# A change to a kernel

A Trainium2 kernel in raw Bass. Each change is traced through the code before it is run; then its result is given, and at the end why.

## The inputs

From the reference program:

~~~python
D_MODEL = 2048
BATCH = 1
SEQ = 256
DEPTH = 1
CHUNK = 64
HEAD_DIM = 128
SWA_Q_HEADS = 8
SWA_KV_HEADS = 2
WINDOW = 128
WINDOW_CHUNKS = WINDOW // CHUNK
SB_HEADS = 8
SB_BLOCK = 128
DN_HEADS = 8
DN_CONV = 4
SWA_Q_W = SWA_Q_HEADS * HEAD_DIM
SWA_KV_W = SWA_KV_HEADS * HEAD_DIM
SB_W = SB_HEADS * HEAD_DIM
DN_W = DN_HEADS * HEAD_DIM
IN_WIDTHS = (SWA_Q_W, SWA_KV_W, SWA_KV_W,
             SB_W, SB_W, SB_W,
             3 * DN_W, DN_HEADS, DN_HEADS, DN_W,
             D_MODEL, D_MODEL, D_MODEL)
N_IN = sum(IN_WIDTHS)
N_GROUPS = 4
EXPERTS_PER_GROUP = 8
N_EXPERTS = N_GROUPS * EXPERTS_PER_GROUP
TOP_K = 2
D_EXPERT = 512
MOE_BLOCK = 128
PLE_DIM = 256
kernel_name = "hybrid_swa_stickbreak_gdn_hiermoe"
~~~

The reference program's inputs, by name, type and shape:

~~~text
x: float32 [1, 256, 2048]
p: float32 [1, 1, 256, 256]
mix_norm: float32 [1, 2048]
w_in: float32 [1, 2048, 14864]
swa_q_norm: float32 [1, 128]
swa_k_norm: float32 [1, 128]
swa_sinks: float32 [1, 8]
sb_q_norm: float32 [1, 128]
sb_k_norm: float32 [1, 128]
dn_conv: float32 [1, 4, 3072]
dn_a_log: float32 [1, 8]
dn_dt_bias: float32 [1, 8]
dn_out_norm: float32 [1, 128]
w_branch_a: float32 [1, 1024, 2048]
w_branch_b: float32 [1, 1024, 2048]
w_branch_c: float32 [1, 1024, 2048]
w_out: float32 [1, 2048, 2048]
ffn_norm: float32 [1, 2048]
w_group: float32 [1, 2048, 4]
b_group: float32 [1, 4]
w_router: float32 [1, 2048, 32]
b_router: float32 [1, 32]
w_e_gate: float32 [1, 32, 2048, 512]
w_e_up: float32 [1, 32, 2048, 512]
w_e_down: float32 [1, 32, 512, 2048]
ple_norm: float32 [1, 2048]
w_ple_gate: float32 [1, 2048, 2048]
w_ple_proj: float32 [1, 256, 2048]
~~~

## The kernel

This version passes the check below. Parts that the changes do not touch are left out, as marked.

~~~python
import concourse.bass as bass
from concourse import mybir
from contextlib import ExitStack
F32 = mybir.dt.float32
F32R = mybir.dt.float32r
I32 = mybir.dt.int32
ALU = mybir.AluOpType
ACT = mybir.ActivationFunctionType
AX = mybir.AxisListType
ds = bass.ds
P = 128
D = 2048
KT = D // P
S = 256
TT = S // P
CH = 64
NCH = S // CH
NH = 8
# ... lines 19 to 21 left out
GATE = 8720
N_IN = GATE + 3 * D
NE, NG, EPG = 32, 4, 8
# ... lines 25 to 28 left out
HS = P ** -0.5
EPS = 1e-6
BIG = 1e30
F_NGC, F_BETA, F_BEG, F_KD, F_SINK, F_EGL, F_CONV = 0, 2, 4, 6, 8, 9, 13
NF = 25
# ... lines 34 to 39 stand in the diff
    ctx = ExitStack()
    with ctx:
        def sb(name, shape, dt=F32):
            return ctx.enter_context(nc.sbuf_tensor(name, shape, dt))
        sems = {}
        base = {name: (group, i) for group, names in (
            ("pool_step", ("iota", "ident", "consts")),
            ("pe_step", ("rows_bc", "abT", "ab_tok", "ksw_ss", "vT", "gc", "logits", "counts", "slots", "pT_mm")),
            ("act_step", ("x_rms", "abT_sb", "ksw_sq", "ksw_rt", "v_raw", "vt_sw", "ab_sp", "gc_exp", "egl", "x1_rms", "gexps",
                          "x3_rms")),
            ("dve_step", ("eps", "rb", "kT_sw", "ab_v", "g", "gc_sb", "maxes", "chosen", "windows", "jobs", "sel",
# ... lines 51 to 64 stand in the diff
                sems[name] = ctx.enter_context(nc.semaphore(name))
            return sems[name]
        def event(name, n):
            name, before = base.get(name, (name, 0))
            return sem(name), n + before
        ring_at = -(-nc.sbuf_base // 32) * 32
        ring = sb("ring", [P, 24576])
        x_tok_at = -(-nc.sbuf_base // 32) * 32
        x_tok = sb("x_tok", [P, TT, D])
        xnT_at = -(-nc.sbuf_base // 32) * 32
        xnT = sb("xnT", [P, KT, S])
        mo_at = -(-nc.sbuf_base // 32) * 32
# ... lines 77 to 83 stand in the diff
        nBb = hp[:, 2048:4096].rearrange("p (h s) -> p h s", h=NH)
        slot = [ring[:, 2048 * s:2048 * s + 2048].rearrange("p (t n) -> p t n", t=KT) for s in range(8)]
        arenas = [[ring, 16384, 24576], [mo, 0, 4096]]
        def tmp(n):
            for a in arenas:
# ... lines 89 to 94 left out
        za, sp, am, smx, pT = (tmp(384) for _ in range(5))
# ... lines 96 to 107 left out
        sm = sb("sm", [P, 16])
        head = sb("head", [P, NF, NH])
# ... lines 110 to 117 left out
        ident, ones, nones, negL, upper, capdn, nmask, cumc, sufc = (
            sb(n, [P, P]) for n in ("ident", "ones", "nones", "negL", "upper", "capdn", "nmask", "cumc", "sufc"))
# ... lines 120 to 133 left out
        tail = mo[:, KT * (NSLOT + WIN):10240]
# ... lines 135 to 138 left out
        ysb = raw_dn[:, :, :].rearrange("p a b -> p (a b)")[:, 0:512]
        pple = xnT[:, :, :].rearrange("p t s -> p (t s)").rearrange("p (t n) -> p t n", t=TT)
        h_tok = hp[:, :].rearrange("p (t k c) -> p t k c", t=TT, k=KT)
        x_n = hp[:, :].rearrange("p (t n) -> p t n", t=TT)
# ... lines 143 to 149 stand in the diff
        wl = [nc.alloc_sbuf_tensor_at(f"wl{p}", [P, KT, P], F32R, offset=ring_at + 8192 * p) for p in range(PAIRS)]
        h_hi = nc.alloc_sbuf_tensor_at("h_hi", [P, TT, KT, P], F32R, offset=xnT_at)
        h_lo = nc.alloc_sbuf_tensor_at("h_lo", [P, TT, KT, P], F32R, offset=hp_at)
        sel = nc.alloc_sbuf_tensor_at("sel", [P, TT, NSLOT], F32R, offset=mo_at + 4 * KT * (NSLOT + WIN))
        x3h = nc.alloc_sbuf_tensor_at("x3h", [P, KT, S], F32R, offset=mo_at + 4 * 4096)
        x3l = nc.alloc_sbuf_tensor_at("x3l", [P, KT, S], F32R, offset=hp_at)
# ... lines 156 to 169 stand in the diff
        bank = [ctx.enter_context(nc.psum_tensor(f"bank{i}", [P, 512], F32)) for i in range(8)]
        ab_psum = bank[6][:, 64:96].rearrange("p (t n) -> p t n", t=TT)
        w_in_v = w_in.rearrange("a (t p) n -> p (a t) n", p=P)
        w_br_v = [w.rearrange("a (t p) n -> p (a t) n", p=P) for w in (w_branch_a, w_branch_b, w_branch_c)]
        w_out_v = w_out.rearrange("a (t p) n -> p (a t) n", p=P)
# ... lines 175 to 185 left out
        def _(sp):
            sp.dma_start(x_tok[:], x.rearrange("a (t p) n -> p (a t) n", p=P)).then_inc(sem("x_in"), 16)
            sp.dma_start(ng[:], mix_norm.rearrange("a (t p) -> p (a t)", p=P)).then_inc(sem("ng_in"), 16)
            for s, c in enumerate((SWK, SWK + P)):
                sp.dma_start(slot[s], w_in_v[:, :, c:c + P]).then_inc(sem(f"full{s}"), 16)
            small = [(abw[:], w_in_v[:, :, DNAB:DNAB + 16]),
# ... lines 192 to 203 left out
            for i, (to, of) in enumerate(small):
                sp.dma_start(to, of).then_inc(sem("small_in"), 16)
            assert len(small) == SMALL
            for s, c in enumerate((SWV, SWV + P)):
                sp.dma_start(slot[2 + s], w_in_v[:, :, c:c + P]).then_inc(sem(f"full{2 + s}"), 16)
            for s in range(8):
                sp.wait_ge(*event("tile_mm", s + 1))
                sp.dma_start(slot[s % PAIRS], w_in_v[:, :, ds(tile_cols(s, 0), P)]).then_inc(sem(f"full{s % PAIRS}"), 16)
            with sp.Fori(1, NH) as h:
                for s in range(8):
# ... lines 214 to 249 stand in the diff
                sp.dma_start(pin[:, j, :], p.rearrange("l a (t p) n -> p (l a t) n", p=P)[:, j, :]).then_inc(sem("p_in"), 16)
            sp.dma_start(wpp[:], wpp_v).then_inc(sem("p_in"), 16)
            with sp.Fori(1, NE) as e:
                for i in range(6):
# ... lines 254 to 261 left out
            for j in range(NPL):
                for t in range(TT):
                    sp.wait_ge(*event("result", 2 * j + t + 1))
                    sp.dma_start(out_v[:, t, j * PN:j * PN + PN], x_tok[:, t, j * PN:j * PN + PN])\
# ... lines 266 to 268 left out
        def _(pool):
            sel_ = pool.affine_select
            pool.iota(ioi, pattern=[[1, NSLOT + WIN]], base=0, channel_multiplier=0)
            pool.memset(ident[:], 0.0)
# ... lines 273 to 277 left out
            pool.drain()
            pool.tensor_copy(iota[:], ioi).then_inc(sem("iota"), 1)
            sel_(out=ident[:], in_=ident[:], compare_op=ALU.not_equal, fill=1.0, base=0, pattern=[[-1, P]],
                 channel_multiplier=1).then_inc(sem("ident"), 1)
            sel_(out=negL[:], in_=nones[:], compare_op=ALU.is_ge, fill=0.0, base=0, pattern=[[-1, P]], channel_multiplier=1)
            sel_(out=upper[:], in_=ones[:], compare_op=ALU.is_gt, fill=0.0, base=0, pattern=[[1, P]], channel_multiplier=-1)
            for b in (0, 2):
                sel_(out=capsb[:, b, :], in_=capsb[:, b, :], compare_op=ALU.is_gt, fill=-BIG, base=0,
                     pattern=[[1, P]], channel_multiplier=-1)
            sel_(out=capdn[:], in_=capdn[:], compare_op=ALU.is_ge, fill=-BIG, base=0, pattern=[[1, P]], channel_multiplier=-1)
            sel_(out=nmask[:], in_=nones[:], compare_op=ALU.is_gt, fill=0.0, base=0, pattern=[[1, P]], channel_multiplier=-1)
            sel_(out=cumc[:], in_=ones[:], compare_op=ALU.is_ge, fill=0.0, base=0, pattern=[[1, P]], channel_multiplier=-1)
            sel_(out=sufc[:], in_=ones[:], compare_op=ALU.is_gt, fill=0.0, base=0, pattern=[[-1, P]], channel_multiplier=1)
            pool.drain()
# ... lines 292 to 294 left out
            pool.drain()
            pool.memset(sufc[CH:P, 0:CH], 0.0)
            pool.memset(masksw[CH:P, 1, CH:P], -BIG)
            pool.drain()
            pool.memset(masksw[0:CH, 0, CH:P], -BIG)
            pool.memset(masksw[0:CH, 2, CH:P], -BIG)
            pool.drain()
            pool.memset(masksw[:, 1, 0:CH], -BIG)
            pool.tensor_scalar(desc[:, 0:NG], iota[:, 0:NG], -1.0, float(NG), ALU.mult, ALU.add)
            pool.tensor_scalar(desc[:, NG:NG + NE], iota[:, 0:NE], -1.0, float(NE), ALU.mult, ALU.add)
            pool.tensor_scalar(thr[:], iota[0:NE, 0:8], float(WIN), float(WIN), ALU.mult, ALU.add)
            pool.drain().then_inc(sem("consts"), 1)
            def lo(p, t):
                pool.wait_ge(*event("w_hi", t + 1))
                pool.tensor_tensor(wl[p][:], slot[p], wh[p][:], ALU.subtract).then_inc(sem("w_lo"), 1)
            lo(0, 0)
            for i in range(8):
                t, k = i // 4, 4 * (i % 4)
                pool.wait_ge(*event("x_hi", i + 1))
                pool.tensor_tensor(xl[:, k:k + 4, t * P:t * P + P], xnT[:, k:k + 4, t * P:t * P + P],
                                   xh[:, k:k + 4, t * P:t * P + P], ALU.subtract).then_inc(sem("x_lo"), 1)
            lo(1, 1)
            pool.wait_ge(*event("small_in", 16 * SMALL))
            pool.tensor_copy(abh[:], abw)
            pool.drain()
            pool.tensor_tensor(abl[:], abw, abh[:], ALU.subtract).then_inc(sem("ab_parts"), 1)
            lo(2, 2)
            lo(3, 3)
            for s in range(8):
                lo(s % PAIRS, PRO + s)
# ... lines 325 to 336 stand in the diff
                    .then_inc(sem("h_lo"), 1)
            def ple_lo(j):
                pool.wait_ge(*event("p_hi", j + 1))
                pool.tensor_tensor(pll[j % 4][:], pl_slot[j % 4], plh[j % 2][:], ALU.subtract).then_inc(sem("p_lo"), 1)
            ple_lo(0)
            ple_lo(1)
            for i in range(8):
                t, k = i // 4, 4 * (i % 4)
                pool.wait_ge(*event("x3_hi", i + 1))
                pool.tensor_tensor(x3l[:, k:k + 4, t * P:t * P + P], x3T[:, k:k + 4, t * P:t * P + P],
                                   x3h[:, k:k + 4, t * P:t * P + P], ALU.subtract).then_inc(sem("x3_lo"), 1)
# ... lines 348 to 350 left out
        def _(pe):
            mm = pe.matmul
            pe.wait_ge(*event("ident", 1))
            def transposes(src, ready, evac, base):
                for i in range(8):
                    t, k = i // 4, 4 * (i % 4)
                    if i % 4 == 0:
                        pe.wait_ge(*event(ready, base // 4 + t + 1))
                    if i >= 4:
                        pe.wait_ge(*event(evac, base + i - 3))
                    for j in range(4):
                        m = pe.transpose(bank[2 + i % 4][:, j * P:j * P + P], src(t, k + j), ident[:])
                    m.then_inc(sem(evac + "_in"), 1)
            transposes(lambda t, k: x_n[:, t, k * P:k * P + P], "x_n", "xnT", 0)
            def tile(to, p, t, part=0, parts=1):
                steps = [(wh[p], x_, k) for k in range(KT) for x_ in (xh, xl)] + [(wl[p], xh, k) for k in range(KT)]
                n = len(steps) // parts
                if part == 0:
                    pe.wait_ge(*event("w_hi", t + 1))
                for i in range(part * n, part * n + n):
                    w_, x_, k = steps[i]
                    if i == 2 * KT:
                        pe.wait_ge(*event("w_lo", t + 1))
                    m = mm(to, w_[:, k, :], x_[:, k, :], start=(i == 0), stop=(i == len(steps) - 1))
                return m
            pe.wait_ge(*event("x_lo", 8))
            for g in range(2):
                tile(bank[0][:, g * S:g * S + S], g, g).then_inc(sem("tile_mm"), 1)
# ... lines 379 to 382 left out
            for i, (w_, x_) in enumerate(((abh, xh), (abh, xl), (abl, xh))):
# ... lines 384 to 391 left out
            for g in range(2):
                tile(bank[1][:, g * S:g * S + S], 2 + g, 2 + g).then_inc(sem("tile_mm"), 1)
# ... lines 394 to 408 left out
            def dense(h, q):
                s = q // 4
                if q % 4 == 0 and not (isinstance(h, int) and 8 * h + s < 2):
                    pe.wait_ge(*event("raw", 8 * h + s - 1))
                m = tile(bank[s % 2][:, 0:S], s % PAIRS, 8 * h + s + PRO, q % 4, 4)
                if q % 4 == 3:
                    m.then_inc(sem("tile_mm"), 1)
            def mix(m, n, dense):
# ... lines 417 to 505 left out
                for c in range(NCH):
                    t, r0 = c // 2, CH * (c % 2)
                    r = slice(r0, r0 + CH)
                    cc = slice(c * CH, c * CH + CH)
# ... lines 510 to 530 left out
                pe.wait_ge(*event("dn_osq", n))
                mm(bank[2][:, 0:S], ones[:], sq_dn[:, 0:S], start=True, stop=True).then_inc(sem("dn_oss"), 1)
            pe.wait_ge(*event("kT_sw", 1))
            pe.wait_ge(*event("v_raw", 1))
            for q in range(32):
# ... lines 536 to 578 stand in the diff
                for k in range(KT):
                    m = mm(bank[6][:, t * 36:t * 36 + 36], xnT[:, k, t * P:t * P + P], wr[:, k, :],
                           start=(k == 0), stop=(k == KT - 1))
            m.then_inc(sem("logits"), 1)
            pe.wait_ge(*event("chosen", 1))
# ... lines 584 to 595 left out
            mm(bank[2][:, 64:96], nwb, ident[0:NE, 0:NE], start=True, stop=True).then_inc(sem("slots"), 1)
# ... lines 597 to 612 left out
            def window(v, full, last):
                pe.wait_ge(*event("xw", v))
                pe.wait_ge(*event("hidden", v))
                for i, b in ((0, 0), (1, 0), (2, 1), (3, 1)):
                    pe.wait_ge(*event(f"mfull{i}", full))
                    for k in range(8):
                        for j in range(4):
# ... lines 620 to 622 left out
                            if last and i == 2 and k == 0 and j == 0:
# ... lines 624 to 637 left out
                pe.transpose(bank[2][:, S:S + P], hh, ident[:]).then_inc(sem("hT_mm"), 1)
                pe.wait_ge(*event("hidT", v))
                for i in range(2):
                    pe.wait_ge(*event(f"mfull{4 + i}", full))
# ... lines 642 to 650 left out
            def expert(e, e1):
                more = pe.value_load(jobs[0:1, 0, ds(e, 1)], min_val=0, max_val=7)
# ... lines 653 to 660 left out
            more = pe.value_load(jobs[0:1, 0, NE - 1:NE], min_val=0, max_val=7)
            w0 = pe.value_load(jobs[0:1, 1, NE - 1:NE], min_val=0, max_val=64)
            for t in range(TT):
                combine(w0 + more + 2, t).then_inc(sem("c_mm"), 1)
# ... lines 665 to 680 left out
            for i in range(NPL * TT):
                j, t = i // TT, i % TT
                b, rows_ = bank[4 + (i + 2) % 4][:, 0:PN], slice(t * P, t * P + P)
                if t == 0:
                    pe.wait_ge(*event("p_hi", j + 1))
# ... lines 686 to 691 left out
                if t == 0:
                    pe.wait_ge(*event("p_lo", j + 1))
# ... lines 694 to 703 left out
        def _(act):
            def f(out, in_, func, **kw):
                return act.activation(out, in_, func, **kw)
            def load_exp_ln():
                act.add_instruction(mybir.InstLoadActFuncSet(act_func_set_id=EXP_LN_SET, name=nc.get_next_instruction_name(),
                                                             engine=mybir.EngineType.Activation))
            def inverse_root(to, of, scale):
                f(to, of, ACT.Ln, scale=scale, bias=epsb[:, 0:1])
                act.drain()
                return f(to, to, ACT.Exp, scale=-0.5)
            load_exp_ln()
            def mean_squares(ready):
                for t in range(TT):
                    f(dump, x_tok[:, t, :], ACT.Square, accum_out=rs2[:, t:t + 1])
                    act.drain()
                inverse_root(rs2[:, 4:6], rs2[:, 0:2], 1.0 / D).then_inc(sem(ready), 1)
            act.wait_ge(*event("x_in", 16))
            act.wait_ge(*event("eps", 1))
            mean_squares("x_rms")
            def hi(h, s):
                p, before = s % PAIRS, 0 if isinstance(h, int) and h < 0 else 1 + 2 * h + s // PAIRS
                act.wait_ge(*event(f"full{p}", 16 * (before + 1)))
                f(wh[p][:], slot[p], ACT.Copy).then_inc(sem("w_hi"), 1)
            hi(-1, 0)
            hi(-1, 1)
            for i in range(8):
                t, k = i // 4, 4 * (i % 4)
                act.wait_ge(*event("xnT", i + 1))
                f(xh[:, k:k + 4, t * P:t * P + P], xnT[:, k:k + 4, t * P:t * P + P], ACT.Copy).then_inc(sem("x_hi"), 1)
# ... lines 733 to 735 left out
            f(abT[0:16, :], bank[7][0:16, 0:S], ACT.Copy).then_inc(sem("abT_sb"), 1)
            act.wait_ge(*event("tile_mm", 2))
            f(sq_sb, bank[0][:], ACT.Square).then_inc(sem("ksw_sq"), 1)
# ... lines 739 to 742 left out
            act.wait_ge(*event("tile_mm", 4))
            f(sq_dn, bank[1][:], ACT.Copy).then_inc(sem("v_raw"), 1)
            act.wait_ge(*event("vT", 1))
            f(vt_sw, bank[3][:].rearrange("p (g n) -> p g n", g=2), ACT.Copy).then_inc(sem("vt_sw"), 1)
# ... lines 747 to 750 left out
            act.drain()
            f(gt[:, 1, :], gt[:, 1, :], ACT.Exp, scale=-1.0)
            act.drain()
# ... lines 754 to 758 left out
            for i in range(0, 8, 2):
# ... lines 760 to 762 left out
                act.drain().then_inc(sem("Gb"), 1)
            f(head[:, F_EGL:F_EGL + 4, :], Gb.rearrange("p h (c s) -> p c h s", c=NCH)[:, :, :, CH - 1], ACT.Exp)\
                .then_inc(sem("egl"), 1)
            def evacuate(s, h):
                to = (raw_dn[:, 0, 3:], raw_dn[:, 1, 3:], raw_dn[:, 2, 3:], raw_v, raw_sb[:, 0, :], raw_sb[:, 1, :],
                      raw_z, raw_sw)[s]
                act.wait_ge(*event("tile_mm", 8 * h + s + PRO + 1))
                f(to, bank[s % 2][:, 0:S], ACT.Copy).then_inc(sem("raw"), 1)
            def mix(n, evac, hi, sigmoid_conv):
                act.drain()
                f(sq_sb, raw_sb[:, :, :].rearrange("p a s -> p (a s)"), ACT.Square).then_inc(sem("sb_sq"), 1)
                act.wait_ge(*event("dn_silu", n))
                f(sq_dn, cv[:, 0:2 * S], ACT.Square).then_inc(sem("dn_sq"), 1)
                f(sq_sw, raw_sw, ACT.Square).then_inc(sem("sw_sq"), 1)
# ... lines 777 to 780 left out
                act.wait_ge(*event("head", n))
# ... lines 782 to 787 left out
                f(v_sb, bank[5][:, 0:S].rearrange("p (t n) -> p t n", t=TT), ACT.Copy).then_inc(sem("sb_v"), 1)
# ... lines 789 to 792 left out
                act.drain()
                f(za, za, ACT.Exp, scale=-1.0)
                act.drain()
# ... lines 796 to 798 left out
                f(eG, Gb[:, ds(n - 1, 1), :].rearrange("p a s -> p (a s)"), ACT.Exp).then_inc(sem("dn_eg"), 1)
# ... lines 800 to 810 left out
                f(smx[:, P:3 * P], smx[:, P:3 * P], ACT.Exp, bias=sm[:, 3:4], accum_out=sm[:, 5:6])
                f(sm[:, 6:8], sm[:, 2:4], ACT.Exp, bias=hs[:, F_SINK:F_SINK + 1]).then_inc(sem("sw_exp"), 1)
# ... lines 813 to 816 left out
                f(pm, bank[7][:, 0:S], ACT.Copy).then_inc(sem("dn_roundp"), 1)
                act.wait_ge(*event("sw_prT", n))
                f(pT, bank[4][:, 0:384], ACT.Copy).then_inc(sem("sw_pT"), 1)
                hi(5)
                for r in range(5):
                    act.wait_ge(*event("dn_sqr", 6 * n - 5 + r))
                    f(pm, bank[7][:, 0:S], ACT.Copy).then_inc(sem("dn_roundp"), 1)
                    if r == 0:
                        act.wait_ge(*event("sw_av", n))
                        f(outs[:, 0, ds(n - 1, 1), :].rearrange("p a s -> p (a s)"), bank[5][:, 0:S], ACT.Copy)\
                            .then_inc(sem("sw_out"), 1)
                    if r == 3:
                        hi(6)
                    if r == 4:
                        f(ez, raw_z, ACT.Sigmoid).then_inc(sem("z_sig"), 1)
                        sigmoid_conv()
                    if r == 2:
                        evac(3)
                        act.wait_ge(*event("sb_av", n))
                        f(outs[:, 1, ds(n - 1, 1), :].rearrange("p a s -> p (a s)"), bank[5][:, S:2 * S], ACT.Copy)\
                            .then_inc(sem("sb_out"), 1)
                act.wait_ge(*event("dn_w", n))
                f(nwT, bank[7][:, 0:S], ACT.Copy, scale=-1.0).then_inc(sem("dn_nw"), 1)
                evac(4)
                hi(7)
                evac(5)
                hi(8)
# ... lines 844 to 846 left out
                f(sq_dn[:, 0:S], bank[4][:, 0:S], ACT.Square).then_inc(sem("dn_osq"), 1)
                hi(9)
# ... lines 849 to 851 left out
            def conv_sig(n):
                act.wait_ge(*event("dn_conv", n))
                f(ex, cv, ACT.Sigmoid).then_inc(sem("dn_sig"), 1)
            for s in range(8):
                hi(0, s + 2)
                evacuate(s, 0)
                if s == 5:
# ... lines 859 to 887 stand in the diff
            inverse_root(rs2[:, 4:6], rs2[:, 0:2], 1.0 / D).then_inc(sem("x1_rms"), 1)
            act.wait_ge(*event("logits", 1))
            for t in range(TT):
                f(h_hi[:, t, :, :], h_tok[:, t, :, :], ACT.Copy).then_inc(sem("h_hi"), 1)
            act.wait_ge(*event("maxes", 1))
            f(rsm[:, 8, :], rsm[:, 7, :], ACT.Exp)
            for t in range(TT):
                f(lg[:, t, 0:NG], lg[:, t, 0:NG], ACT.Exp, bias=rsm[:, 6, t:t + 1], accum_out=rsm[:, 9, t:t + 1])
            act.drain().then_inc(sem("gexps"), 1)
            for k in range(1, KT, 2):
                act.wait_ge(*event("gather_mm", k + 1))
                act.wait_ge(*event("gathered", k))
                f(xs[:, k, 0:NSLOT], bank[2 + k % 4][:], ACT.Copy, scale=ngf[:, k:k + 1]).then_inc(sem("gathered"), 1)
            def window(v):
                act.wait_ge(*event("gate_mm", v))
                f(eg, bank[0][:, 0:P], ACT.Sigmoid).then_inc(sem("gate_sig"), 1)
                act.wait_ge(*event("swT_mm", v))
                f(swT, bank[2][:, 0:S].rearrange("p (t n) -> p t n", t=TT), ACT.Copy).then_inc(sem("swT"), 1)
                act.wait_ge(*event("hT_mm", v))
                f(hT, bank[2][:, S:S + P], ACT.Copy).then_inc(sem("hidT"), 1)
                act.wait_ge(*event("y_mm", v))
                f(ysb, bank[3][:], ACT.Copy).then_inc(sem("y"), 1)
            act.wait_ge(*event("jobs", 1))
            with act.Fori(0, NE) as e:
                more = act.value_load(jobs[0:1, 0, ds(e, 1)], min_val=0, max_val=7)
                w0 = act.value_load(jobs[0:1, 1, ds(e, 1)], min_val=0, max_val=64)
                with act.Fori(0, more + 1) as w:
                    window(w0 + w + 1)
                act.drain().then_inc(sem("mused5"), 1)
            def ple_hi(j):
                act.wait_ge(*event(f"plfull{j % 4}", 16 * (j // 4 + 1)))
                f(plh[j % 2][:], pl_slot[j % 4], ACT.Copy).then_inc(sem("p_hi"), 1)
            ple_hi(0)
            ple_hi(1)
            load_exp_ln()
            act.wait_ge(*event("x2_all", 1))
            mean_squares("x3_rms")
            for i in range(8):
                t, k = i // 4, 4 * (i % 4)
                act.wait_ge(*event("x3T", i + 1))
                f(x3h[:, k:k + 4, t * P:t * P + P], x3T[:, k:k + 4, t * P:t * P + P], ACT.Copy).then_inc(sem("x3_hi"), 1)
            for i in range(NPL * TT):
# ... lines 930 to 933 left out
                f(pe_e[i % 2], bank[4 + (i + 2) % 4][:, 0:PN], ACT.Sigmoid).then_inc(sem("ple_sig"), 1)
# ... lines 935 to 937 left out
        def _(dve):
            tt, ts, stt = dve.tensor_tensor, dve.tensor_scalar, dve.scalar_tensor_tensor
            def nxt():
                dve.drain()
# ... lines 942 to 951 left out
            for t in range(TT):
                ts(x_n[:, t, :], x_tok[:, t, :], rs2[:, 4 + t:5 + t], None, ALU.mult).then_inc(sem("x_n"), 1)
# ... lines 954 to 971 left out
            tt(g_(0), ab_psum[:, :, 0:8], bc(rb[:, 0:8].unsqueeze(1), [P, TT, 8]), ALU.add).then_inc(sem("ab_v"), 1)
# ... lines 973 to 994 left out
            for i in range(8):
# ... lines 996 to 998 left out
                if i >= 1:
                    j = i - 1
                    if j % 2 == 0:
                        dve.wait_ge(*event("Gb", j // 2 + 1))
                        dve.engine_nop().then_inc(sem("diag_bc"), 1)
# ... lines 1004 to 1010 left out
            dve.drain().then_inc(sem("head"), 1)
            def tap(j, n):
                if j == 0:
                    dve.wait_ge(*event("raw", 8 * n - 5))
# ... lines 1015 to 1027 left out
            def mix(n, next_tap, next_silu):
                one = ds(n - 1, 1)
                dve.drain()
# ... lines 1031 to 1058 left out
                ts(sm[:, 2:4], sm[:, 0:2], hs[:, F_SINK:F_SINK + 1], -1.0, ALU.max, ALU.mult).then_inc(sem("sw_max"), 1)
# ... lines 1060 to 1067 left out
                dve.tensor_copy(p4[:, :, 1, :], bc(ident[:].unsqueeze(1), [P, TT, P])).then_inc(sem("dn_round"), 1)
                dve.wait_ge(*event("dn_eg", n))
                tt(eG, eG, qk_dn[:, 0:S], ALU.mult).then_inc(sem("decays_used"), 1)
# ... lines 1071 to 1073 left out
                tt(sm[:, 8:10], sm[:, 4:6], sm[:, 6:8], ALU.add)
                nxt()
                dve.reciprocal(sm[:, 10:12], sm[:, 8:10])
                nxt()
                ts(smx[:, 0:P], smx[:, 0:P], sm[:, 10:11], None, ALU.mult)
                ts(smx[:, P:3 * P], smx[:, P:3 * P], sm[:, 11:12], None, ALU.mult).then_inc(sem("sw_pr"), 1)
                for r in range(6):
# ... lines 1081 to 1084 left out
                    i = tt(p4[:, :, 1, :], b6[:, :, 1, :], p4[:, :, 1, :], ALU.add)
# ... lines 1086 to 1091 left out
                for c in range(NCH):
                    t, r = c // 2, slice(CH * (c % 2), CH * (c % 2) + CH)
                    dve.wait_ge(*event("dn_v", 4 * n - 3 + c))
                    dve.tensor_copy(vn[r, t * P:t * P + P], bank[6][r, t * P:t * P + P]).then_inc(sem("dn_vn"), 1)
                    if c < NCH - 1:
# ... lines 1097 to 1099 left out
                        else:
                            i = stt(state, state, hs[:, F_EGL + c:F_EGL + c + 1], bank[7][:, S:S + P], ALU.mult, ALU.add)
# ... lines 1102 to 1105 left out
                stt(outs[:, 2, one, :].rearrange("p a s -> p (a s)"), bank[4][:, 0:S], gains[:, 4:5], r_dn[:, 0:S],
                    ALU.mult, ALU.mult).then_inc(sem("head"), 1)
            for j in range(4):
                tap(j, 1)
            silu(1)
# ... lines 1111 to 1137 stand in the diff
                   ALU.mult).then_inc(sem("h_tok"), 1)
            evac_T(xnT, "hT", ngf)
            dve.wait_ge(*event("logits", 1))
            R = lambda i: rsm[:, i, :]
            b8 = lambda i, w: bc(rsm[:, i, :].unsqueeze(2), [P, TT, w])
            lp = bank[6][:, 0:72].rearrange("p (t n) -> p t n", t=TT)
            tt(lg[:], lp, bc(rb[:, 24:60].unsqueeze(1), [P, TT, 36]), ALU.add)
# ... lines 1145 to 1158 left out
            ts(gm, g4, 1.0, BIG, ALU.subtract, ALU.mult)
# ... lines 1160 to 1165 left out
            for t in range(TT):
                e4 = el[:, t, :].rearrange("p (g e) -> p g e", g=NG)
                tt(e4, e4, bc(gm[:, t, :].unsqueeze(2), [P, NG, EPG]), ALU.add)
            nxt()
            def first_max(m, first, one_hot, scratch):
# ... lines 1171 to 1176 left out
                dve.tensor_reduce(R(first), scratch, AX.X, ALU.max)
                nxt()
                tt(one_hot, bc(desc[:, NG:].unsqueeze(1), [P, TT, NE]), b8(first, NE), ALU.is_equal)
# ... lines 1180 to 1182 left out
            stt(el, oh1, -3e38, el, ALU.mult, ALU.add)
            nxt()
            first_max(4, 5, oh2, rt[:, 5])
            tt(R(7), R(4), R(2), ALU.subtract).then_inc(sem("maxes"), 1)
            O = rt[:, 6]
            tt(O, oh1, oh2, ALU.add).then_inc(sem("chosen"), 1)
# ... lines 1189 to 1195 left out
            ts(nwb, bc(thr[:, 0:1], [NE, P]), 1.0, None, ALU.add).then_inc(sem("windows"), 1)
# ... lines 1197 to 1214 left out
            ts(jobs[0:1, 0, :], bank[2][0:1, 64:96], 1.0, None, ALU.subtract).then_inc(sem("jobs"), 1)
# ... lines 1216 to 1240 left out
            dve.drain().then_inc(sem("y"), 1)
            dve.engine_nop().then_inc(sem("hidden"), 1)
            dve.engine_nop().then_inc(sem("x2"), 1)
            def add(v, t):
# ... lines 1245 to 1249 left out
            def window(v, c):
                dve.tensor_copy(xw, xs[:, :, ds(c, WIN)]).then_inc(sem("xw"), 1)
# ... lines 1252 to 1262 left out
            with dve.Fori(0, NE) as e:
                more = dve.value_load(jobs[0:1, 0, ds(e, 1)], min_val=0, max_val=7)
# ... lines 1265 to 1272 left out
            more = dve.value_load(jobs[0:1, 0, NE - 1:NE], min_val=0, max_val=7)
# ... lines 1274 to 1276 left out
            dve.drain().then_inc(sem("x2_all"), 1)
# ... lines 1278 to 1286 left out
            for t in range(TT):
                ts(x3n[:, t, :], x_tok[:, t, :], rs2[:, 4 + t:5 + t], None, ALU.mult).then_inc(sem("x3n"), 1)
# ... lines 1289 to 1291 left out
            for i in range(NPL * TT):
# ... lines 1293 to 1297 left out
                tt(x_tok[:, t, c], x_tok[:, t, c], pe_e[i % 2], ALU.add).then_inc(sem("result"), 1)
# ... lines 1299 to 1316 left out
~~~

## The check

Each version is built for the chip and then run in the instruction-level simulator with its race detector on. The run must end, and the outputs must be finite and agree with the reference within bounds. A version can fail by a data race, a semaphore race, a deadlock, NaN or inf, wrong values, a read of memory that it has not written, or a refusal by the build. The simulator fills memory that was never written with NaN and refuses most reads of bytes that still belong to an earlier tile.

## Change 1, to the kernel above

~~~diff
--- before.py
+++ after.py
@@ -34,6 +34,14 @@
 SMALL = 19
 EXP_LN_SET = 6
 PAIRS, PRO = 4, 4
+NG_U, NU, POOL_UNITS = 72, 88, 8
+def gate_units(i):
+    return range(4) if i == 0 else range(6 * i - 2, 6 * i + 2)
+def branch_units(i):
+    return range(6 * i + 8, 6 * i + 10) if i < 11 else range(70, 72)
+def out_units(n):
+    return range(NG_U + 4 * n, NG_U + 4 * n + 4)
+TRANSPOSE_AT = (26, 44, 62, 73)
 def hybrid_trunk(nc, x, p, mix_norm, w_in, swa_q_norm, swa_k_norm, swa_sinks, sb_q_norm, sb_k_norm, dn_conv,
                  dn_a_log, dn_dt_bias, dn_out_norm, w_branch_a, w_branch_b, w_branch_c, w_out, ffn_norm, w_group,
                  b_group, w_router, b_router, w_e_gate, w_e_up, w_e_down, ple_norm, w_ple_gate, w_ple_proj, out):
@@ -51,14 +59,13 @@
                           "x2_all", "pT"))) for i, name in enumerate(names)}
         base.update(h_tok=("x_n", 2), x3n=("x_n", 4), hT=("xnT", 8), hT_in=("xnT_in", 8), x3T=("xnT", 16),
                     x3T_in=("xnT_in", 16))
-        for b in range(3):
-            base[f"gfull{b}"] = (f"full{b}", 16 * (1 + 2 * NH))
-        base["g_hi"], base["g_lo"] = ("w_hi", PRO + 8 * NH), ("w_lo", PRO + 8 * NH)
+        for b in range(PAIRS):
+            base[f"ufull{b}"] = (f"full{b}", 16 * (1 + 2 * NH))
+        base["u_hi"], base["u_lo_pool"] = ("w_hi", PRO + 8 * NH), ("w_lo", PRO + 8 * NH)
         for b in range(4):
             base[f"plfull{b}"] = (f"mfull{b}", 16 * NE)
         base["x3_hi"], base["x3_lo"] = ("x_hi", 8), ("x_lo", 8)
-        base["p_hi"], base["p_lo"] = ("w_hi", PRO + 8 * NH + 3 * KT), ("w_lo", PRO + 8 * NH + 3 * KT)
-        base["wofull2"], base["wofull3"] = ("full0", 16 * (1 + 2 * NH + KT)), ("wofull0", 16)
+        base["p_hi"], base["p_lo"] = ("w_hi", PRO + 8 * NH + NU), ("w_lo", PRO + 8 * NH + POOL_UNITS)
         def sem(name):
             name = base.get(name, (name, 0))[0]
             if name not in sems:
@@ -77,7 +84,6 @@
         mo = sb("mo", [P, 10240])
         hp_at = -(-nc.sbuf_base // 32) * 32
         hp = sb("hp", [P, 4096])
-        merged = mo[:, 0:4096].rearrange("p (f s) -> p f s", f=KT)
         outs = mo[:, 4096:10240].rearrange("p (b h s) -> p b h s", b=3, h=NH)
         xs = mo[:, 0:KT * (NSLOT + WIN)].rearrange("p (t s) -> p t s", t=KT)
         Gb = hp[:, 0:2048].rearrange("p (h s) -> p h s", h=NH)
@@ -143,7 +149,7 @@
         x3T = hp[:, :].rearrange("p (t s) -> p t s", t=KT)
         x3n = mo[:, 0:4096].rearrange("p (t n) -> p t n", t=TT)
         dump = mo[:, 4096:6144]
-        br_slot = [hp[:, 1024 * b:1024 * b + 1024].rearrange("p (t n) -> p t n", t=8) for b in range(3)]
+        unit_slot = [ring[:, 2048 * i:2048 * i + 2048].rearrange("p (t n) -> p t n", t=4) for i in range(PAIRS)]
         xh = nc.alloc_sbuf_tensor_at("xh", [P, KT, S], F32R, offset=x_tok_at)
         xl = nc.alloc_sbuf_tensor_at("xl", [P, KT, S], F32R, offset=xnT_at)
         wh = [nc.alloc_sbuf_tensor_at(f"wh{p}", [P, KT, P], F32R, offset=ring_at + 8192 * (PAIRS + p)) for p in range(PAIRS)]
@@ -156,14 +162,19 @@
         plh = [nc.alloc_sbuf_tensor_at(f"plh{i}", [P, KT, 256], F32R, offset=ring_at + 16384 * (4 + i)) for i in range(2)]
         pll = [nc.alloc_sbuf_tensor_at(f"pll{i}", [P, KT, 256], F32R, offset=ring_at + 16384 * i) for i in range(4)]
         abh, abl = (nc.alloc_sbuf_tensor_at(n, [P, KT, 16], F32R, offset=mo_at + 4 * o) for n, o in (("abh", 8192), ("abl", 8448)))
-        wo_slot = [ring[:, c:c + 8192].rearrange("p (t n) -> p t n", t=KT) for c in (16384, 8192, 0, 16384)]
+        uh = [nc.alloc_sbuf_tensor_at(f"uh{i}", [P, 4, 512], F32R, offset=ring_at + 8192 * (PAIRS + i)) for i in range(PAIRS)]
+        ul = [nc.alloc_sbuf_tensor_at(f"ul{i}", [P, 4, 512], F32R, offset=ring_at + 8192 * i) for i in range(PAIRS)]
+        oh = nc.alloc_sbuf_tensor_at("oh", [P, 3, NH, S], F32R, offset=ring_at + 4 * 16384)
+        ol = nc.alloc_sbuf_tensor_at("ol", [P, 3, NH, S], F32R, offset=mo_at + 4 * 4096)
+        mh = nc.alloc_sbuf_tensor_at("mh", [P, KT, S], F32R, offset=mo_at)
+        ml = nc.alloc_sbuf_tensor_at("ml", [P, KT, S], F32R, offset=hp_at)
+        esig = [ring[:, 22528 + 512 * t:23040 + 512 * t] for t in range(TT)]
+        macc = [ring[:, 23552 + 512 * t:24064 + 512 * t] for t in range(TT)]
         m_flat = [ring[:, 4096 * i:4096 * i + 4096].rearrange("p (a n) -> p a n", a=1) for i in range(6)]
         m_gu = [ring[:, 4096 * i:4096 * i + 4096].rearrange("p (t n) -> p t n", t=8) for i in range(4)]
         m_down = [ring[:, 4096 * i:4096 * i + 4096].rearrange("p (a t n) -> p a t n", a=1, t=2) for i in (4, 5)]
         PN, NPL = 256, D // 256
         pl_slot = [ring[:, 4096 * i:4096 * i + 4096].rearrange("p (t n) -> p t n", t=KT) for i in range(4)]
-        esig = [ring[:, 14336 + 256 * b:14592 + 256 * b] for b in range(3)]
-        macc = ring[:, 15104:15360]
         pe_e = [mo[:, 8192 + 256 * i:8448 + 256 * i] for i in range(2)]
         wpp = hp[:, :].rearrange("p (t n) -> p t n", t=2)
         pin = raw_sb
@@ -214,36 +225,40 @@
                     sp.wait_ge(*event("tile_mm", 8 * h + s + 1))
                     sp.dma_start(slot[s % PAIRS], w_in_v[:, :, ds(tile_cols(s, 1) + (h - 1) * P, P)])\
                         .then_inc(sem(f"full{s % PAIRS}"), 16)
-            for b in range(3):
-                sp.wait_ge(*event("tile_mm", 8 * NH + b + 1))
-                sp.dma_start(slot[b], w_in_v[:, :, GATE + b * D:GATE + b * D + P]).then_inc(sem(f"gfull{b}"), 16)
-            sp.wait_ge(*event("decays_used", NH))
-            for b in range(3):
-                sp.dma_start(br_slot[b], w_br_v[b][:, :, 0:P]).then_inc(sem(f"bfull{b}"), 16)
-            sp.wait_ge(*event("head", NH + 1))
-            sp.dma_start(wo_slot[0], w_out_v[:, :, 0:512]).then_inc(sem("wofull0"), 16)
-            with sp.Fori(1, KT) as f:
-                for b in range(3):
-                    sp.wait_ge(*event(f"gused{b}", f))
-                    sp.dma_start(slot[b], w_in_v[:, :, ds(GATE + b * D + f * P, P)]).then_inc(sem(f"gfull{b}"), 16)
-                    sp.wait_ge(*event(f"bused{b}", f))
-                    sp.dma_start(br_slot[b], w_br_v[b][:, :, ds(P + (f - 1) * P, P)]).then_inc(sem(f"bfull{b}"), 16)
+            def unit_load(u):
+                if u < PAIRS:
+                    sp.wait_ge(*event("tile_mm", 8 * NH + u + 1))
+                else:
+                    sp.wait_ge(*event("unit_mm", u - PAIRS + 1))
+                if u >= NG_U:
+                    n, k = (u - NG_U) // 4, 4 * ((u - NG_U) % 4)
+                    of = w_out_v[:, k:k + 4, 512 * n:512 * n + 512]
+                else:
+                    for i in range(12):
+                        n, b = i // 3, i % 3
+                        if u in gate_units(i):
+                            k = 4 * (u - gate_units(i)[0])
+                            of = w_in_v[:, k:k + 4, GATE + b * D + 512 * n:GATE + b * D + 512 * n + 512]
+                        if u in branch_units(i):
+                            k = 4 * (u - branch_units(i)[0])
+                            of = w_br_v[b][:, k:k + 4, 512 * n:512 * n + 512]
+                sp.dma_start(unit_slot[u % PAIRS], of).then_inc(sem(f"ufull{u % PAIRS}"), 16)
+            for u in range(NU):
+                unit_load(u)
+                if u == 74:
+                    sp.wait_ge(*event("unit_mm", gate_units(11)[3] + 1))
+                    sp.dma_start(x_tok[:], x.rearrange("a (t p) n -> p (a t) n", p=P)).then_inc(sem("x_in"), 16)
             def expert_piece(i, e):
                 if i < 2:
                     return sp.dma_start(m_flat[i], weg_v[:, ds(e, 1), i * 4096:i * 4096 + 4096])
                 if i < 4:
                     return sp.dma_start(m_flat[i], weu_v[:, ds(e, 1), (i - 2) * 4096:(i - 2) * 4096 + 4096])
                 return sp.dma_start(m_down[i - 4], wed_v[:, ds(e, 1), 2 * (i - 4):2 * (i - 4) + 2, :])
-            for b in range(3):
-                sp.wait_ge(*event(f"gused{b}", KT))
-            sp.wait_ge(*event("merged", KT))
-            sp.dma_start(wo_slot[1], w_out_v[:, :, 512:1024]).then_inc(sem("wofull1"), 16)
-            sp.dma_start(x_tok[:], x.rearrange("a (t p) n -> p (a t) n", p=P)).then_inc(sem("x_in"), 16)
-            sp.dma_start(wo_slot[2], w_out_v[:, :, 1024:1536]).then_inc(sem("wofull2"), 16)
-            sp.wait_ge(*event("wo_mm", 2))
-            sp.dma_start(wo_slot[3], w_out_v[:, :, 1536:2048]).then_inc(sem("wofull3"), 16)
-            for i in (2, 3, 0, 1, 4, 5):
-                sp.wait_ge(*event("wo_mm", (6, 4, 8)[i // 2]))
+            for i in (4, 5, 0, 2, 1, 3):
+                if i == 4:
+                    sp.wait_ge(*event("mT_lo", 8))
+                elif i < 4:
+                    sp.wait_ge(*event("unit_mm", NU - 2 + 2 * (i % 2)))
                 expert_piece(i, 0).then_inc(sem(f"mfull{i}"), 16)
             sp.wait_ge(*event("gathered", KT))
             for j in range(TT):
@@ -325,12 +340,10 @@
             with pool.Fori(1, NH) as h:
                 for s in range(8):
                     lo(s % PAIRS, 8 * h + s + PRO)
-            def gates_lo(f):
-                for b in range(3):
-                    lo(b, 3 * f + b + PRO + 8 * NH)
-            gates_lo(0)
-            with pool.Fori(1, KT) as f:
-                gates_lo(f)
+            for u in range(POOL_UNITS):
+                pool.wait_ge(*event("u_hi", u + 1))
+                pool.tensor_tensor(ul[u % PAIRS][:], unit_slot[u % PAIRS], uh[u % PAIRS][:], ALU.subtract)\
+                    .then_inc(sem("u_lo_pool"), 1)
             for t in range(TT):
                 pool.wait_ge(*event("h_hi", t + 1))
                 pool.tensor_tensor(h_lo[:, t, :, :], h_tok[:, t, :, :], h_hi[:, t, :, :], ALU.subtract)\
@@ -536,43 +549,72 @@
                 dense(0, q)
             with pe.Fori(1, NH) as h:
                 mix(h - 1, h, lambda q: dense(h, q))
+            def unit(u, to, hi, lo, k0, first, last, part=0, parts=1):
+                p = u % PAIRS
+                steps = [(x_, w_, t, k) for x_, w_ in ((hi, uh), (lo, uh), (hi, ul)) for t in range(TT) for k in range(4)]
+                n = len(steps) // parts
+                if part == 0:
+                    pe.wait_ge(*event("u_hi", u + 1))
+                for j in range(part * n, part * n + n):
+                    x_, w_, t, k = steps[j]
+                    if j == 16 and u < POOL_UNITS:
+                        pe.wait_ge(*event("u_lo_pool", u + 1))
+                    elif j == 16:
+                        pe.wait_ge(*event("u_lo", u - POOL_UNITS + 1))
+                    m = mm(to[t][:], x_(k0 + k, t), w_[p][:, k, :], start=(first and j < 8 and k == 0),
+                           stop=(last and j >= 16 and k == 3))
+                if part == parts - 1:
+                    m.then_inc(sem("unit_mm"), 1)
+            tok = lambda t: slice(t * P, t * P + P)
+            def gate_unit(i, j, part=0, parts=1):
+                unit(gate_units(i)[j], bank[2 * (i % 2):2 * (i % 2) + 2], lambda k, t: xh[:, k, tok(t)],
+                     lambda k, t: xl[:, k, tok(t)], 4 * j, j == 0, j == 3, part, parts)
             def first_gates(q):
-                if 12 <= q < 28 and q % 2 == 0:
-                    b, part = (q - 12) // 8, (q - 12) // 2 % 4
-                    if part == 0:
-                        pe.wait_ge(*event("raw", 8 * NH + b - 1))
-                    m = tile(bank[b][:, 0:S], b, PRO + 8 * NH + b, part, 4)
-                    if part == 3:
-                        m.then_inc(sem(f"gused{b}"), 1)
+                if q == 0:
+                    pe.wait_ge(*event("raw", 8 * NH))
+                gate_unit(0, q // 8, q % 8, 8)
             mix(NH - 1, NH, first_gates)
             pe.wait_ge(*event("head", NH + 1))
-            def gates(f, first):
-                for b in range(3):
-                    if not first:
-                        pe.wait_ge(*event(f"gsig{b}", f))
-                    if not first or b == 2:
-                        tile(bank[b][:, 0:S], b, 3 * f + b + PRO + 8 * NH).then_inc(sem(f"gused{b}"), 1)
-                    pe.wait_ge(*event(f"bfull{b}", (f + 1) * 16))
-                    if not first:
-                        pe.wait_ge(*event("merged", f))
-                    for k in range(8):
-                        m = mm(bank[3 + b][:, 0:S], br_slot[b][:, k, :], outs[:, b, k, :], start=(k == 0), stop=(k == 7))
-                    m.then_inc(sem(f"bused{b}"), 1)
-            gates(0, True)
-            with pe.Fori(1, KT) as f:
-                gates(f, False)
-            pe.wait_ge(*event("merged", KT))
+            def gate(i):
+                if i >= 2:
+                    pe.wait_ge(*event("gsig", 2 * i - 2))
+                for j in range(4):
+                    gate_unit(i, j)
+            def branch(i):
+                b = i % 3
+                if i >= 1:
+                    pe.wait_ge(*event("prod", 2 * i))
+                if i < 3:
+                    pe.wait_ge(*event("o_hi", b + 1))
+                    pe.wait_ge(*event("o_lo", b + 1))
+                for j in range(2):
+                    unit(branch_units(i)[j], bank[4:6], lambda k, t: oh[:, b, k, tok(t)],
+                         lambda k, t: ol[:, b, k, tok(t)], 4 * j, j == 0, j == 1)
+            def merged_transposes(n):
+                for t in range(TT):
+                    pe.wait_ge(*event("merged", 2 * n + t + 1))
+                    if n:
+                        pe.wait_ge(*event("mT_lo", 2 * n - 1 + t))
+                    for j in range(4):
+                        m = pe.transpose(bank[6 + t][:, j * P:j * P + P], macc[t][:, j * P:j * P + P], ident[:])
+                    m.then_inc(sem("mT_in"), 1)
+            for i in range(12):
+                if i < 11:
+                    gate(i + 1)
+                if i in (3, 6, 9):
+                    merged_transposes(i // 3 - 1)
+                branch(i)
             for n in range(4):
-                for t in range(TT):
-                    i = 2 * n + t
-                    if t == 0:
-                        pe.wait_ge(*event(f"wofull{n}", 16))
-                    if i >= 2:
-                        pe.wait_ge(*event("x1", i - 1))
-                    for k in range(KT):
-                        m = mm(bank[6 + t][:], merged[:, k, t * P:t * P + P], wo_slot[n][:, k, :],
-                               start=(k == 0), stop=(k == KT - 1))
-                    m.then_inc(sem("wo_mm"), 1)
+                pe.wait_ge(*event("gsig", 22 + 2 * n if n < 2 else 24))
+                if n >= 2:
+                    pe.wait_ge(*event("x1", 2 * n - 2))
+                for j in range(4):
+                    if n == 0:
+                        pe.wait_ge(*event("mT_lo", 2 * j + 2))
+                    unit(out_units(n)[j], bank[2 * (n % 2):2 * (n % 2) + 2], lambda k, t: mh[:, k, tok(t)],
+                         lambda k, t: ml[:, k, tok(t)], 4 * j, j == 0, j == 3)
+                    if n == 0 and j == 0:
+                        merged_transposes(3)
             transposes(lambda t, k: h_tok[:, t, k, :], "h_tok", "hT", 0)
             pe.wait_ge(*event("hT", 8))
             for t in range(TT):
@@ -859,29 +901,46 @@
                     conv_sig(1)
             with act.Fori(1, NH) as h:
                 mix(h, lambda s: evacuate(s, h), lambda s: hi(h, s), lambda: conv_sig(h + 1))
-            mix(NH, lambda s: None, lambda s: hi(NH, s) if s == 2 else None, lambda: None)
-            def gate_hi(b, t):
-                act.wait_ge(*event(f"gfull{b}", 16 * (t + 1)))
-                f(wh[b][:], slot[b], ACT.Copy).then_inc(sem("g_hi"), 1)
-            def gates(f1, more):
-                for b in range(3):
-                    act.wait_ge(*event(f"gused{b}", f1))
-                    f(esig[b], bank[b][:, 0:S], ACT.Sigmoid).then_inc(sem(f"gsig{b}"), 1)
-                    if more:
-                        gate_hi(b, f1)
-            gates(1, True)
-            with act.Fori(2, KT) as f1:
-                act.wait_ge(*event("merged", f1 - 1))
-                gates(f1, True)
-            act.wait_ge(*event("merged", KT - 1))
-            gates(KT, False)
-            load_exp_ln()
-            for i in range(8):
-                n, t = i // 2, i % 2
-                act.wait_ge(*event("x1", i + 1))
-                f(dump[:, n * 512:n * 512 + 512], x_tok[:, t, n * 512:n * 512 + 512], ACT.Square,
-                  accum_out=sm[:, 4 * t + n:4 * t + n + 1])
-                act.drain()
+            def unit_hi(u):
+                act.wait_ge(*event(f"ufull{u % PAIRS}", 16 * (u // PAIRS + 1)))
+                f(uh[u % PAIRS][:], unit_slot[u % PAIRS], ACT.Copy).then_inc(sem("u_hi"), 1)
+            def first_units(s):
+                if s in (2, 3, 5, 6, 7, 8):
+                    unit_hi(s if s < 4 else s - 1)
+            mix(NH, lambda s: None, first_units, lambda: None)
+            def sig(i):
+                act.wait_ge(*event("unit_mm", gate_units(i)[3] + 1))
+                if i:
+                    act.wait_ge(*event("prod", 2 * i))
+                for t in range(TT):
+                    f(esig[t], bank[2 * (i % 2) + t][:], ACT.Sigmoid).then_inc(sem("gsig"), 1)
+            def merged_hi(n):
+                for t in range(TT):
+                    act.wait_ge(*event("mT_in", 2 * n + t + 1))
+                    f(mh[:, 4 * n:4 * n + 4, t * P:t * P + P], bank[6 + t][:].rearrange("p (k n) -> p k n", k=4), ACT.Copy)\
+                        .then_inc(sem("mT_hi"), 1)
+            def x1_squares(n):
+                for t in range(TT):
+                    act.wait_ge(*event("x1", 2 * n + t + 1))
+                    f(dump[:, n * 512:n * 512 + 512], x_tok[:, t, n * 512:n * 512 + 512], ACT.Square,
+                      accum_out=sm[:, 4 * t + n:4 * t + n + 1])
+                    act.drain()
+            act.wait_ge(*event("head", NH + 1))
+            for b in range(3):
+                f(oh[:, b, :, :], outs[:, b, :, :], ACT.Copy).then_inc(sem("o_hi"), 1)
+            sig(0)
+            for u in range(8, NU):
+                if u % 6 == 5 and u // 6 < 12 and u > 5:
+                    sig(u // 6)
+                if u - 3 in TRANSPOSE_AT:
+                    merged_hi(TRANSPOSE_AT.index(u - 3))
+                if u == 80:
+                    load_exp_ln()
+                if u in (83, 87):
+                    x1_squares((u - 83) // 4)
+                unit_hi(u)
+            x1_squares(2)
+            x1_squares(3)
             for t in range(TT):
                 f(sm[:, 8 + 4 * t:12 + 4 * t], sm[:, 4 * t:4 * t + 4], ACT.Copy, accum_out=rs2[:, t:t + 1])
             act.drain()
@@ -1111,27 +1170,48 @@
             with dve.Fori(1, NH) as h:
                 mix(h, lambda j: tap(j, h + 1), lambda: silu(h + 1))
             mix(NH, lambda j: None, lambda: None)
-            def gates(f1, at_):
-                for b in range(3):
-                    dve.wait_ge(*event(f"gsig{b}", f1))
-                    dve.wait_ge(*event(f"bused{b}", f1))
-                    i = tt(esig[b], esig[b], bank[3 + b][:, 0:S], ALU.mult)
-                    if b:
-                        nxt()
-                        to = macc if b == 1 else merged[:, at_, :].rearrange("p a s -> p (a s)")
-                        i = tt(to, esig[b], esig[0] if b == 1 else macc, ALU.add)
-                i.then_inc(sem("merged"), 1)
-            dve.wait_ge(*event("head", NH + 1))
-            gates(1, ds(0, 1))
-            with dve.Fori(2, KT + 1) as f1:
-                gates(f1, ds(f1 - 1, 1))
-            for i in range(8):
-                n, t = i // 2, i % 2
-                dve.wait_ge(*event("wo_mm", i + 1))
-                o = x_tok[:, t, n * 512:n * 512 + 512]
-                if i == 0:
-                    dve.wait_ge(*event("x_in", 32))
-                tt(o, o, bank[6 + t][:], ALU.add).then_inc(sem("x1"), 1)
+            def unit_lo(u):
+                dve.wait_ge(*event("u_hi", u + 1))
+                tt(ul[u % PAIRS][:], unit_slot[u % PAIRS], uh[u % PAIRS][:], ALU.subtract).then_inc(sem("u_lo"), 1)
+            def prod(i):
+                b = i % 3
+                dve.wait_ge(*event("gsig", 2 * i + 2))
+                dve.wait_ge(*event("unit_mm", branch_units(i)[1] + 1))
+                if i >= 3 and b == 0:
+                    dve.wait_ge(*event("mT_in", 2 * (i // 3)))
+                for t in range(TT):
+                    tt(macc[t] if b == 0 else esig[t], esig[t], bank[4 + t][:], ALU.mult).then_inc(sem("prod"), 1)
+                if b:
+                    nxt()
+                    for t in range(TT):
+                        m = tt(macc[t], macc[t], esig[t], ALU.add)
+                        if b == 2:
+                            m.then_inc(sem("merged"), 1)
+            def merged_lo(n):
+                for t in range(TT):
+                    dve.wait_ge(*event("mT_hi", 2 * n + t + 1))
+                    tt(ml[:, 4 * n:4 * n + 4, t * P:t * P + P], bank[6 + t][:].rearrange("p (k n) -> p k n", k=4),
+                       mh[:, 4 * n:4 * n + 4, t * P:t * P + P], ALU.subtract).then_inc(sem("mT_lo"), 1)
+            def x1_add(n):
+                dve.wait_ge(*event("unit_mm", out_units(n)[3] + 1))
+                dve.wait_ge(*event("x_in", 32))
+                for t in range(TT):
+                    o = x_tok[:, t, n * 512:n * 512 + 512]
+                    tt(o, o, bank[2 * (n % 2) + t][:], ALU.add).then_inc(sem("x1"), 1)
+            for b in range(3):
+                dve.wait_ge(*event("o_hi", b + 1))
+                tt(ol[:, b, :, :], outs[:, b, :, :], oh[:, b, :, :], ALU.subtract).then_inc(sem("o_lo"), 1)
+            for u in range(POOL_UNITS, NU):
+                if u % 6 == 1 and u >= 13 and (u - 13) // 6 < 11:
+                    prod((u - 13) // 6)
+                if u == 75:
+                    prod(11)
+                if u - 3 in TRANSPOSE_AT:
+                    merged_lo(TRANSPOSE_AT.index(u - 3))
+                if u in (79, 83, 87):
+                    x1_add((u - 79) // 4)
+                unit_lo(u)
+            x1_add(3)
             dve.wait_ge(*event("x1_rms", 1))
             for t in range(TT):
                 ts(h_tok[:, t, :, :], x_tok[:, t, :].rearrange("p (c k) -> p k c", k=KT), rs2[:, 4 + t:5 + t], None,
~~~

### Trace

1. Hunks in order.
- Constants: `gate_units`, `branch_units`, `out_units`, `TRANSPOSE_AT`, NU = 88, POOL_UNITS = 8.
- Names: `ufull0..3` on `full*`, `u_hi` on `w_hi`, `u_lo_pool` on `w_lo`; `p_hi` and `p_lo` offsets change.
- `merged` and `br_slot` go. New: `unit_slot` and `ul` (ring columns 0 to 8192), `uh` (8192 to 16384), `oh` (16384 to 22528), `esig` and `macc` (22528 to 24576), `ol` and `mh` in `mo`, `ml` in `hp`.
- SP: `unit_load` for 88 units, `x_tok` reload, expert loads reordered.
- Pool: low parts of units 0 to 7.
- PE: `unit`, `gate`, `branch`, `merged_transposes`, output units; banks 0 to 7.
- ACT: `unit_hi`, `sig`, `merged_hi`, `x1_squares`.
- DVE: `unit_lo`, `prod`, `merged_lo`, `x1_add`.

2. Unit numbering. `gate_units(0)` = 0..3, (1) = 4..7, (2) = 10..13, (11) = 64..67. `branch_units(0)` = 8, 9, (1) = 14, 15, (10) = 68, 69, (11) = 70, 71. Outputs are 72..87. PE runs gate(i+1) and then branch(i): 4-7, 8-9, 10-13, 14-15, and so on. That order is monotone, so `unit_mm` equals u+1 after unit u.

3. Addresses. Each `uh` is 4*512 fp32 = 8192 bytes at ring_at + 8192*(4+i), the same bytes as `wh`. `ul` lies on `unit_slot` itself; each low-part subtract waits on `u_hi` and writes each element over its own input. `oh` takes 3*8*256 = 6144 columns and ends at 22528, where `esig` starts; `macc[1]` ends at 24576, the ring's width. These fit exactly.

4. Semaphore bases. `full{b}` stands at 16*17 before the units: one prologue load and two per head over eight heads. `hi(7, 8)` and `hi(7, 9)` inside the ACT mix for h = 7 use before = 1+14+2 = 17 and wait for 16*18 on `full0` and `full1`. They therefore make the high parts of units 0 and 1, flat copies of the same 2048 columns. `first_units` adds units 2, 3 and 4 to 7, and the loop adds 8 to 87. The total is 88, which agrees with the new `p_hi` base.

5. Loads. For u < 4, `tile_mm` 65..68 are the last four tiles, slots 0 to 3. For u >= 4, `unit_mm` u-3 means unit u-4 has finished with its slot. Could `unit_hi(4..7)` in the last mix block PE? `unit_hi(4)` stands at `hi(5)` and needs unit 0, done at q = 7, which the ordinary head also needed there. `unit_hi(5)` stands at r == 3 and needs q = 15; the ordinary `evac(3)` at r == 2 already needed q = 15. `unit_hi(6)` needs q = 23, as `evac(5)` right beside it did. `unit_hi(7)` at `hi(8)` needs q = 31; ACT lines 844 to 846 and most of PE's mix are left out, so this one stays undecided.

6. PE `unit` by hand: 24 steps, hi·uh (0 to 7), lo·uh (8 to 15), hi·ul (16 to 23). The start flag falls at j = 0 and 4 of the first unit, once for each of two banks, so no group clears another's bits. With 8 parts, 3 steps each, j = 16 falls in part 5 and its wait is emitted. `gate(i)` waits for `gsig` 2i-2, the sigmoid of gate i-2, which had the same banks. `branch(i)` waits for `prod` 2i before banks 4 and 5 are rewritten.

7. ACT's unit loop by hand. After `head`, the `oh` copies and `sig(0)`, the loop starts at u = 8: `unit_hi(8)`, `unit_hi(9)`, `unit_hi(10)`. At u = 11, 11 % 6 == 5 and 11 // 6 == 1, so `sig(1)` is issued before `unit_hi(11)`. It has `act.wait_ge(*event("unit_mm", gate_units(i)[3] + 1))`, value 8, and then `if i: act.wait_ge(*event("prod", 2 * i))`, value 2. Who brings `prod` to 2?

8. Only `prod(0)` on DVE does: its two multiplies carry `.then_inc(sem("prod"), 1)`. `prod` is in none of the printed base lists. DVE's loop starts at u = 8 and calls `prod((u - 13) // 6)` when `u % 6 == 1 and u >= 13`, so `prod(0)` comes at u = 13, after `unit_lo(8)` to `unit_lo(12)`. `unit_lo(11)` first executes `dve.wait_ge(*event("u_hi", u + 1))`, value 12, meaning `unit_hi(11)` has completed.

9. Can another path raise these counts? `u_hi` after `unit_hi(10)` is 11 relative to its base, and only ACT raises it. ACT is held at `sig(1)` on `prod` 2. DVE is held at `unit_lo(11)` on `u_hi` 12. Pool's loop stops at unit 7 and raises only `u_lo_pool`. PE can run gate(1), units 4 to 7, and branch(0), units 8 and 9, whose low parts DVE has made. It then starts gate(2) at unit 10 and stops at unit 11 for `u_hi` 12. None of that raises `prod` or `u_hi`. The cycle is ACT `sig(1)` -> DVE `prod(0)` -> DVE `unit_lo(11)` -> ACT `unit_hi(11)`. Waits in one engine's stream are met in program order, so it holds under every timing.

10. A middle trip has the same shape: `sig(2)` at ACT u = 17 needs `prod` 4 from DVE at u = 19, beyond `unit_lo(17)`. On the last trip, `sig(11)` at u = 71 needs `prod` 22, given by `prod(10)` at u = 73. The placement is two units too early throughout, not at one edge.

11. Remaining places. For b = 1 or 2, `prod` counts at the multiply, while `tt(macc[t], macc[t], esig[t], ALU.add)` reads `esig` afterwards. `sig(i+1)` waits only for the multiply count, so its overwrite of `esig` could race with that add. The first such case is `sig(2)`, beyond the point where ACT stops. The `x_tok` reload waits for unit 67, the last reader of `xh`. `mT_in`, `mT_hi` and `mT_lo` count two for each n, matching their waits.

12. Ranking. The cross wait at `sig(1)` and `unit_lo(11)` is certain on every schedule and comes before the possible `esig` race. If `unit_hi(7)` were also too early, that too would be a hang. The forecast is a run in which ACT, DVE and PE stop for ever early in the unit phase.

Verdict before the run: it deadlocks (chance of passing: 3 in 100).

### Result

The version read memory that it had not written, or went out of bounds.

~~~text
RuntimeError: Attempt to read data for sbuf tensor uh0_72 (id: 71) accessed memory that's potentially conflicting with
  - wh0_51 (line 155, 
~~~

## Trying a fix

The message, cut after `line 155,`, says that a read through `uh0_72` (id 71) found bytes tied to `wh0_51`. `hi(7, 8)` and `hi(7, 9)` write units 0 and 1 through `wh[0]` and `wh[1]`, while Pool and PE read them through the new `uh` tensors. Step 4 took shared bytes as enough. Making each `uh` a view of its `wh` gives both shapes one owner and also mends `uh1`. Two faults behind it are mended as well. Steps 7 to 10 hold: `sig(i)` goes from ACT u = 6i+5 to 6i+7, opposite `prod(i-1)`. For step 11, `prod` rises only after the add that reads `esig`. Step 5's doubtful `unit_hi(7)` moves to the printed `hi(9)`, after `dn_osq`, before which PE has likely finished unit 3.

~~~diff
--- before.py
+++ after.py
@@ -163,5 +163,5 @@
         pll = [nc.alloc_sbuf_tensor_at(f"pll{i}", [P, KT, 256], F32R, offset=ring_at + 16384 * i) for i in range(4)]
         abh, abl = (nc.alloc_sbuf_tensor_at(n, [P, KT, 16], F32R, offset=mo_at + 4 * o) for n, o in (("abh", 8192), ("abl", 8448)))
-        uh = [nc.alloc_sbuf_tensor_at(f"uh{i}", [P, 4, 512], F32R, offset=ring_at + 8192 * (PAIRS + i)) for i in range(PAIRS)]
+        uh = [w[:, :, :].rearrange("p t n -> p (t n)").rearrange("p (t n) -> p t n", t=4) for w in wh]
         ul = [nc.alloc_sbuf_tensor_at(f"ul{i}", [P, 4, 512], F32R, offset=ring_at + 8192 * i) for i in range(PAIRS)]
         oh = nc.alloc_sbuf_tensor_at("oh", [P, 3, NH, S], F32R, offset=ring_at + 4 * 16384)
@@ -906,6 +906,6 @@
                 f(uh[u % PAIRS][:], unit_slot[u % PAIRS], ACT.Copy).then_inc(sem("u_hi"), 1)
             def first_units(s):
-                if s in (2, 3, 5, 6, 7, 8):
-                    unit_hi(s if s < 4 else s - 1)
+                if s in (2, 3, 5, 6, 7, 9):
+                    unit_hi(s if s < 4 else min(s - 1, 7))
             mix(NH, lambda s: None, first_units, lambda: None)
             def sig(i):
@@ -931,6 +931,6 @@
             sig(0)
             for u in range(8, NU):
-                if u % 6 == 5 and u // 6 < 12 and u > 5:
-                    sig(u // 6)
+                if u % 6 == 1 and 13 <= u < 75:
+                    sig((u - 7) // 6)
                 if u - 3 in TRANSPOSE_AT:
                     merged_hi(TRANSPOSE_AT.index(u - 3))
@@ -1181,5 +1181,7 @@
                     dve.wait_ge(*event("mT_in", 2 * (i // 3)))
                 for t in range(TT):
-                    tt(macc[t] if b == 0 else esig[t], esig[t], bank[4 + t][:], ALU.mult).then_inc(sem("prod"), 1)
+                    m = tt(macc[t] if b == 0 else esig[t], esig[t], bank[4 + t][:], ALU.mult)
+                    if b == 0:
+                        m.then_inc(sem("prod"), 1)
                 if b:
                     nxt()
@@ -1188,4 +1190,6 @@
                         if b == 2:
                             m.then_inc(sem("merged"), 1)
+                    for t in range(TT):
+                        dve.drain().then_inc(sem("prod"), 1)
             def merged_lo(n):
                 for t in range(TT):
~~~

Units 0 and 1 now have one owner for their high parts. At ACT u = 13, `unit_hi(12)` is already issued, so DVE can pass `unit_lo(12)` and run `prod(0)`; `sig(11)` at u = 73 pairs with `prod(10)`. Each `prod` call still counts two, now after its `esig` reads. Risks are the flattened `F32R` view, left-out mix lines and overlaps elsewhere that the early stop hid. The printed counts agree, so a pass is more likely than not. Chance of passing: 66 in 100.

The patched version passed the check.

The pass confirms that the five hunks together meet the check; it was not run on a chip. The view changes no byte, while the later `sig` removes the cycle. The late `prod` orders `sig` after the add, but `branch(i + 1)` then also waits for adds and drains before rewriting banks 4 and 5, an overlap given up. Moving unit 7 to `hi(9)` rests on left-out lines; no run shows a need.

## Why change 1 failed

The check refuses most reads of bytes that still belong to an earlier tile, and in it `uh0` and `wh0` were two tensors at one offset. A shared address was therefore not enough: the copy made under one name did not count as a write under the other. That part is only the checker's objection: a chip would read the right 2048 columns (not run). The old gates wrote and read `wh` under one name, which protected them.

The trace in hindsight. Step 4 counted correctly but stopped short of the fault. It closed on equal bytes and did not ask under which name they were written, although `f(wh[p][:], slot[p], ACT.Copy)` and the separate `alloc_sbuf_tensor_at(f"uh{i}"` were both printed. Step 3 noted the shared address and closed on sizes alone.

Step 12 therefore ranked the hang first, though unit 0 is read by the last head at the latest, before ACT reaches `sig(1)`. The cycle in steps 7 to 9 recounts correctly, but the failing version stopped before a run could show it. The `esig` race of step 11 also recounts correctly and is gone in the patched version; no run showed it alone.

To carry over. When a change gives new tensor names to bytes already allocated under other names, check for each new name who performs the first write, including calls in unchanged loops whose last trip works ahead into the new phase.
